# Two transformer layers: S5 plus stick-breaking attention, convolution, feed-forward, layer norms

A Trainium2 kernel in Tile, and a series of changes to it. Each change is traced through the code, then its result is given.

The kernel holds the residual stream as eight [128, 512] fp32 tiles `X` with features on partitions (tokens, once `residual()` has run), and runs large products on TensorE as three F32R matmuls over high and low parts. The mixer interleaves `qkv`, four `s5_quarter` steps, `gelu`, `glu` and four `attention` steps in the order of `ORDER`, with PSUM shared by the tags "mm", "z" and "av". Later pools serve the feed-forward blocks, the gated depthwise convolution and the layer norms, all but the last of which run over two column halves. `Weights` loads and splits weight chunks ahead of use through rotating slots. Tracked dependencies between tiles order the engines, and `Act` adds edges on ScalarE so that every table function runs behind the load of its own set.

## The inputs

The reference program's inputs, by name, type and shape:

~~~text
x: float32 [1, 512, 1024]
ln1_g: float32 [2, 1024]
ln1_b: float32 [2, 1024]
ln2_g: float32 [2, 1024]
ln2_b: float32 [2, 1024]
ffn_w1: float32 [2, 1024, 4096]
ffn_b1: float32 [2, 4096]
ffn_w2: float32 [2, 4096, 1024]
ffn_b2: float32 [2, 1024]
mix_w_in: float32 [1, 1024, 2048]
mix_b_in: float32 [1, 2048]
s5_lambda_re: float32 [1, 32, 64]
s5_lambda_im: float32 [1, 32, 64]
s5_log_dt: float32 [1, 32]
s5_b_re: float32 [1, 32, 64, 16]
s5_b_im: float32 [1, 32, 64, 16]
s5_c_re: float32 [1, 32, 16, 64]
s5_c_im: float32 [1, 32, 16, 64]
s5_d: float32 [1, 512]
s5_w_glu: float32 [1, 512, 1024]
s5_b_glu: float32 [1, 1024]
mix_w_out: float32 [1, 1024, 1024]
mix_b_out: float32 [1, 1024]
conv_w_pw1: float32 [1, 1024, 2048]
conv_b_pw1: float32 [1, 2048]
conv_w_dw: float32 [1, 31, 1024]
conv_b_dw: float32 [1, 1024]
conv_ln_g: float32 [1, 1024]
conv_ln_b: float32 [1, 1024]
conv_w_pw2: float32 [1, 1024, 1024]
conv_b_pw2: float32 [1, 1024]
~~~

## The kernel

This version passes the check below.

~~~python
import math
from contextlib import ExitStack
import concourse.bass as bass
import concourse.tile as tile
from concourse import mybir
from concourse.masks import make_identity
from concourse._compat import with_exitstack
F32 = mybir.dt.float32
F32R = mybir.dt.float32r
I32 = mybir.dt.int32
AF = mybir.ActivationFunctionType
ALU = mybir.AluOpType
PSUM = bass.MemoryType.PSUM
P = 128
T = 512
H = 256
D = 1024
KT = D // P
ALPHA = 4.0 ** 0.25
EPS = 1e-5
MAGIC = 12582912.0
LOG2E = 1.4426950408889634
LN2HI = 0.693359375
LN2LO = -2.12194440e-4
INV2PI = 0.15915494309189535
C1 = 6.28125
C2 = 0.0019350051879882812
C3 = 3.0199159819e-07
TWOPI = 6.2831850
GELU_C = 0.7978845608028654
GELU_A = 0.044715
CONV = 31
PE_TAPS = ((10,) * 6 + (12, 14), (10,) * 6 + (14, 14))
DBUFS = 6
SPLIT_TILES = 2
GLU_FIRST = True
FFN_BLOCKS = ((8, 8, 8, 8), (8, 8, 8, 4, 4))
LEAD = 5
MIX_BUFS = (3, 4, 1, 4, 3)
ORDER = "q0 s0 s1 q1 a0 s2 s3 q2 gelu a1 q3 a2 glu a3".split()
class Weights:
    def __init__(self, tc, ahead):
        self.tc, self.nc, self.ahead = tc, tc.nc, ahead
        self.slots, self.units, self.raw, self.urgent, self.fence = [], [], None, True, None
        self.done, self.got, self.chunk, self.ready = 0, 0, {}, {}
    def add_slots(self, pool, n):
        self.slots += [(pool, len(self.slots) + i) for i in range(n)]
    def prep_to(self, n):
        if self.urgent:
            with self.tc.high_priority():
                self._prep(n)
        else:
            self._prep(n)
    def _prep(self, n):
        nc = self.nc
        while self.done < min(n, len(self.units)):
            key, src, nk, ncol, off, width = self.units[self.done]
            if key not in self.chunk:
                raw = self.raw.tile([P, nk, width], F32, tag="raw", name=f"raw{self.done}", bufs=2)
                nc.sync.dma_start(raw, src)
                self.chunk[key] = raw
            raw = self.chunk[key][:, :, off : off + ncol]
            pool, s = self.slots[self.done % len(self.slots)]
            hi = pool.tile([P, nk, ncol], F32R, tag=f"whi{s}", name=f"whi{self.done}", bufs=1)
            lo = pool.tile([P, nk, ncol], F32R, tag=f"wlo{s}", name=f"wlo{self.done}", bufs=1)
            i0 = nc.scalar.copy(hi, raw).ins
            i1 = nc.vector.tensor_sub(lo, raw, hi.bitcast(F32)).ins
            if self.fence:
                self.tc.add_manual_dep(i0, self.fence[0], NOSYNC, reason="behind the layer norm")
                self.tc.add_manual_dep(i1, self.fence[1], NOSYNC, reason="behind the layer norm")
            self.ready[self.done] = (hi, lo)
            self.done += 1
    def next(self):
        self.prep_to(self.got + 1 + self.ahead)
        r = self.ready.pop(self.got)
        self.got += 1
        return r
def units_of(name, w, k0, nk, cols, width):
    ncol = 1024 // nk
    out = []
    for c in cols:
        base = c // width * width
        src = w[k0 * P : (k0 + nk) * P, base : base + width].rearrange("(k p) n -> p k n", p=P)
        out.append(((name, k0, base), src, nk, ncol, c - base, width))
    return out
SET = {AF.Sin: "trig_and_small", AF.Exp: "natural_log_exp_and_others", AF.Ln: "natural_log_exp_and_others",
       AF.Tanh: "sigmoid_and_others", AF.Sigmoid: "sigmoid_and_others", AF.Silu: "silu_and_others",
       AF.Abs_reciprocal_sqrt: "abs_reciprocal_sqrt_and_small"}
NOSYNC = mybir.DependencyInfo(mybir.DependencyClass.NoSync, mybir.DependencyReason.DATA)
class Act:
    def __init__(self, tc):
        self.tc, self.nc, self.cur, self.load, self.run = tc, tc.nc, None, None, []
    def __call__(self, out, in_, func, **kw):
        want = SET.get(func)
        if want is None:
            return self.nc.scalar.activation(out, in_, func, **kw).ins
        if want != self.cur:
            load = self.nc.scalar.preload_act_table_set(want).ins
            for name in self.run:
                self.tc.add_manual_dep(load, name, NOSYNC, reason="table set")
            self.cur, self.load, self.run = want, load, []
        ins = self.nc.scalar.activation(out, in_, func, **kw).ins
        self.tc.add_manual_dep(ins, self.load.name, NOSYNC, reason="table set")
        self.run.append(ins.name)
@with_exitstack
def kernel_body(ctx: ExitStack, tc: tile.TileContext, a: dict, out: bass.AP):
    nc = tc.nc
    act = Act(tc)
    V, S, G, PE = nc.vector, nc.scalar, nc.gpsimd, nc.tensor
    cst = ctx.enter_context(tc.tile_pool(name="cst", bufs=1))
    pgp = ctx.enter_context(tc.tile_pool(name="pgp", bufs=1))
    def const(shape, name, dt=F32):
        return cst.tile(shape, dt, tag=name, name=name)
    def page(name, dt=F32R):
        return pgp.tile([P, T], dt, tag="pg", name=name, bufs=24)
    X = [const([P, T], f"X{j}") for j in range(KT)]
    ident = const([P, P], "ident")
    make_identity(nc, ident)
    cf = const([P, P], "cf")
    ones = const([P, P], "ones")
    negs = const([P, P], "negs", F32R)
    tri = const([P, P], "tri", F32R)
    V.memset(ones, 1.0 / D)
    V.memset(cf, -1.0)
    V.tensor_copy(negs, cf)
    G.affine_select(cf, cf, pattern=[[-1, P]], compare_op=ALU.is_ge, fill=0.0, base=0, channel_multiplier=1)
    V.tensor_copy(tri, cf)
    cb = const([P, 2], "cb")
    V.memset(cb[:, 0:1], EPS)
    V.memset(cb[:, 1:2], math.pi / 2)
    eps_c, hpi_c = cb[:, 0:1], cb[:, 1:2]
    vecs = ["s5_b_glu", "mix_b_out", "ln1_g", "ln1_b", "ln2_g", "ln2_b", "ffn_b1", "ffn_b2",
            "conv_b_pw1", "conv_b_dw", "conv_ln_g", "conv_ln_b", "conv_b_pw2"]
    vrow, nrow = {}, 0
    for n in vecs:
        vrow[n] = nrow
        nrow += a[n].shape[0] * a[n].shape[1] // P
    PV = const([P, nrow], "PV")
    bq8 = const([P, 4], "bq8")
    PB = const([P, 16], "PB")
    def pv(n, i):
        if n == "mix_b_in":
            return PB[:, i : i + 1]
        return PV[:, vrow[n] + i : vrow[n] + i + 1]
    def split(hi, lo, src, eng=None):
        S.copy(hi, src)
        (eng or V).tensor_sub(lo, src, hi.bitcast(F32))
    def gemm(ps, w, ksl, xs, c0, c1, start=True, stop=True):
        hi, lo = w
        n = len(xs)
        for k in range(n):
            xh, xl = xs[k]
            for i, (u, v) in enumerate(((hi, xh), (hi, xl), (lo, xh))):
                PE.matmul(ps[:, c0:c1], u[:, k, ksl], v[:, c0:c1],
                          start=start and k == 0 and i == 0, stop=stop and k == n - 1 and i == 2)
    wpool = ctx.enter_context(tc.tile_pool(name="mw", bufs=1))
    mix = ExitStack()
    mps = mix.enter_context(tc.tile_pool(name="mps", bufs=2, space=PSUM))
    att = mix.enter_context(tc.tile_pool(name="att", bufs=2))
    s5 = mix.enter_context(tc.tile_pool(name="s5", bufs=1))
    w_in, w_glu, w_out = a["mix_w_in"][0], a["s5_w_glu"][0], a["mix_w_out"][0]
    units = units_of("u", w_in, 0, 8, range(0, 512, 128), 128)
    for o in ORDER:
        if o[0] == "q":
            for s in range(1, 4):
                units += units_of("qkv", w_in, 0, 8, [512 * s + 128 * int(o[1])], 128)
        elif o == "glu":
            for j in range(2):
                units += units_of("glu", w_glu, 0, 4, [256 * j], 256)
                units += units_of("glu", w_glu, 0, 4, [512 + 256 * j], 256)
    units += units_of("mo", w_out, 0, 4, range(0, D, 256), 256)
    def psum(tag, name, bufs):
        return mps.tile([P, T], F32, tag=tag, name=name, bufs=bufs)
    def mm(name):
        return psum("mm", name, MIX_BUFS[0])
    def zz(name):
        return psum("z", name, MIX_BUFS[1])
    def s5ps(name):
        return psum("z", name, MIX_BUFS[1])
    nat = s5.tile([96, P], F32, tag="nat", name="nat")
    V.memset(nat, 0.0)
    brow = s5.tile([16, P], F32, tag="brow", name="brow")
    S.dma_start(nat[0:16, :], a["s5_lambda_re"][0].rearrange("(r g) n -> r (g n)", g=2))
    S.dma_start(nat[16:32, :], a["s5_lambda_im"][0].rearrange("(r g) n -> r (g n)", g=2))
    nsm = s5.tile([96, 34], F32, tag="nsm", name="nsm")
    S.dma_start(nsm[32:48, 0:2], a["s5_log_dt"][0].rearrange("(r g) -> r g", g=2))
    S.dma_start(nsm[64:80, 0:32], a["s5_d"][0].rearrange("(r f) -> r f", f=32))
    S.dma_start(brow, a["mix_b_in"].rearrange("a (r f) -> (a r) f", f=P))
    V.tensor_copy(nat[32:48].rearrange("r (g n) -> r g n", g=2), nsm[32:48, 0:2].unsqueeze(2).broadcast_to([16, 2, 64]))
    V.tensor_copy(nat[64:80].rearrange("r (t f) -> r t f", t=4), nsm[64:80, 0:32].unsqueeze(1).broadcast_to([16, 4, 32]))
    xin = []
    with tc.high_priority():
        for j in range(KT):
            xt = att.tile([P, 4, P], F32, tag=("spt", "wt", "q", "k")[j % 4], name=f"xin{j}", bufs=(MIX_BUFS[3], MIX_BUFS[4], 2, 2)[j % 4])
            nc.sync.dma_start(xt, a["x"][0][:, P * j : P * (j + 1)].rearrange("(b p) f -> p b f", p=P))
            xin.append(xt)
    W = Weights(tc, 2)
    W.add_slots(wpool, 3)
    W.raw, W.units = s5, units
    W._prep(2)
    Braw = s5.tile([P, 2, 16, 16], F32, tag="Braw", name="Braw")
    Craw = [s5.tile([P, 4, P], F32, tag="sp", name=f"Craw{i}", bufs=6) for i in range(2)]
    for i, n in enumerate(("re", "im")):
        nc.sync.dma_start(Braw[:, i], a[f"s5_b_{n}"][0].rearrange("(r g) n q -> (g n) r q", g=2))
        csrc = a[f"s5_c_{n}"][0].rearrange("(i g) p n -> (g p) i n", i=4)
        for h in range(2):
            nc.sync.dma_start(Craw[i][:, :, h * 64 : (h + 1) * 64], csrc)
    rows = s5.tile([P, 2, P], F32, tag="sp", name="rows", bufs=6)
    V.memset(rows, 0.0)
    for n in vecs:
        src = a[n].rearrange("a (r f) -> (a r) f", f=P)
        r0, m = vrow[n], a[n].shape[0] * a[n].shape[1] // P
        done = 0
        while done < m:
            half, at = divmod(r0 + done, P)
            c = min(m - done, P - at)
            nc.sync.dma_start(rows[at : at + c, half, :], src[done : done + c])
            done += c
    parp = zz("parp")
    PE.transpose(parp[:, :96], nat, ident[:96, :96])
    PE.transpose(parp[:, 96:112], brow, ident[:16, :16])
    par = s5.tile([P, 96], F32, tag="par", name="par")
    V.tensor_copy(par, parp[:, :96])
    V.tensor_copy(PB, parp[:, 96:112])
    V.tensor_scalar(bq8, PB[:, 4:8], 0.125, None, op0=ALU.mult)
    xs = []
    for j in range(KT):
        ps = (mm if j % 2 else s5ps)(f"xT{j}")
        for b in range(4):
            last = PE.transpose(ps[:, b * P : (b + 1) * P], xin[j][:, b, :], ident).ins
        xh, xl = page(f"x0h{j}"), page(f"x0l{j}")
        split(xh, xl, ps)
        G.tensor_tensor(X[j], xh.bitcast(F32), xl.bitcast(F32), op=ALU.add)
        xs.append((xh, xl))
    Cd = s5.tile([P, 2, 16, 16], F32, tag="Cd", name="Cd")
    with tc.issue_after(last):
        for i in range(2):
            cp = zz(f"cp{i}")
            for b in range(4):
                PE.transpose(cp[:, b * P : (b + 1) * P], Craw[i][:, b, :], ident)
            cv = cp.rearrange("p (r g q) -> p r g q", g=2, q=16)
            for h in range(2):
                hp = slice(h * 64, h * 64 + 64)
                V.tensor_copy(Cd[hp, i], cv[hp, :, h, :])
    LR, LI, LDT, DD = par[:, 0:16], par[:, 16:32], par[:, 32:48], par[:, 64:80]
    cnt = [0]
    def small(w=16, dt=F32):
        cnt[0] += 1
        return s5.tile([P, w], dt, tag=f"sm{cnt[0]}", name=f"sm{cnt[0]}")
    def ts(o, x, s1, s2, op0, op1):
        V.tensor_scalar(o, x, s1, s2, op0=op0, op1=op1)
        return o
    def tt(o, x, y, op):
        V.tensor_tensor(o, x, y, op=op)
        return o
    def stt(o, x, s, y, op0, op1):
        V.scalar_tensor_tensor(o, x, s, y, op0=op0, op1=op1)
        return o
    def exps(x):
        xc = ts(small(), x, -87.0, 88.0, ALU.max, ALU.min)
        k = ts(small(), xc, LOG2E, MAGIC, ALU.mult, ALU.add)
        ts(k, k, MAGIC, None, ALU.subtract, ALU.bypass)
        r = stt(small(), k, -LN2HI, xc, ALU.mult, ALU.add)
        stt(r, k, -LN2LO, r, ALU.mult, ALU.add)
        s = ts(small(), r, 1.0 / math.factorial(8), None, ALU.mult, ALU.bypass)
        for n in range(7, 0, -1):
            stt(s, s, 1.0 / math.factorial(n), r, ALU.add, ALU.mult)
        ki = ts(small(16, I32), k, 127.0, 8388608.0, ALU.add, ALU.mult)
        p2 = ki.bitcast(F32)
        e = stt(small(), s, 1.0, p2, ALU.add, ALU.mult)
        m = tt(small(), s, p2, ALU.mult)
        em1 = stt(small(), p2, -1.0, m, ALU.add, ALU.add)
        return e, em1
    ts(LR, LR, -1e-4, None, ALU.min, ALU.bypass)
    dt, _ = exps(LDT)
    er, em1 = exps(tt(small(), LR, dt, ALU.mult))
    th = tt(small(), LI, dt, ALU.mult)
    kk = ts(small(), th, INV2PI, MAGIC, ALU.mult, ALU.add)
    ts(kk, kk, MAGIC, None, ALU.subtract, ALU.bypass)
    for c in (C1, C2, C3):
        stt(th, kk, -c, th, ALU.mult, ALU.add)
    sn, cs, ab = small(), small(), small()
    act(sn, th, AF.Sin, scale=0.5)
    act(ab, th, AF.Abs)
    act(cs, ab, AF.Sin, bias=hpi_c, scale=-0.5)
    t1 = tt(small(), er, sn, ALU.mult)
    mi = stt(small(), t1, 2.0, cs, ALU.mult, ALU.mult)
    tt(t1, t1, sn, ALU.mult)
    mr = stt(small(), t1, -2.0, em1, ALU.mult, ALU.add)
    d2, t2 = small(), small()
    tt(d2, LR, LR, ALU.mult)
    tt(t2, LI, LI, ALU.mult)
    tt(d2, d2, t2, ALU.add)
    V.reciprocal(d2, d2)
    cr, ci = small(), small()
    tt(cr, mr, LR, ALU.mult)
    tt(t2, mi, LI, ALU.mult)
    tt(cr, cr, t2, ALU.add)
    tt(cr, cr, d2, ALU.mult)
    tt(ci, mi, LR, ALU.mult)
    tt(t2, mr, LI, ALU.mult)
    tt(ci, ci, t2, ALU.subtract)
    tt(ci, ci, d2, ALU.mult)
    PW = s5.tile([P, 2, 5, 16], F32, tag="PW", name="PW")
    V.memset(PW[:, 0, 0, :], 1.0)
    V.memset(PW[:, 1, 0, :], 0.0)
    ts(PW[:, 0, 1, :], mr, 1.0, None, ALU.add, ALU.bypass)
    V.tensor_copy(PW[:, 1, 1, :], mi)
    def cmul(oR, oI, xR, xI, yR, yI, shape):
        m = [s5.tile(shape, F32, tag=f"cm{len(shape)}{i}", name="cm") for i in range(2)]
        tt(m[0], xR, yR, ALU.mult)
        tt(m[1], xI, yI, ALU.mult)
        oR(m[0], m[1])
        tt(m[0], xR, yI, ALU.mult)
        tt(m[1], xI, yR, ALU.mult)
        oI(m[0], m[1])
    def sub_to(o):
        return lambda x, y: tt(o, x, y, ALU.subtract)
    def add_to(o):
        return lambda x, y: tt(o, x, y, ALU.add)
    for k in (2, 3, 4):
        h = 1 if k < 4 else 2
        cmul(sub_to(PW[:, 0, k, :]), add_to(PW[:, 1, k, :]), PW[:, 0, k - h, :], PW[:, 1, k - h, :],
             PW[:, 0, h, :], PW[:, 1, h, :], [P, 16])
    EE = s5.tile([P, 2, 4, 16], F32, tag="EE", name="EE")
    crb, cib = cr.unsqueeze(1).broadcast_to([P, 4, 16]), ci.unsqueeze(1).broadcast_to([P, 4, 16])
    def rev(o, op):
        def f(x, y):
            for k in range(4):
                tt(o[:, 3 - k, :], x[:, k, :], y[:, k, :], op)
        return f
    cmul(rev(EE[:, 0], ALU.subtract), rev(EE[:, 1], ALU.add), PW[:, 0, 0:4, :], PW[:, 1, 0:4, :], crb, cib, [P, 4, 16])
    r4, u4, uh, ul = small(), small(), small(), small()
    tt(r4, er, er, ALU.mult)
    tt(r4, r4, r4, ALU.mult)
    ts(u4, th, 4.0 * INV2PI, None, ALU.mult, ALU.bypass)
    ts(kk, u4, MAGIC, MAGIC, ALU.add, ALU.subtract)
    tt(u4, u4, kk, ALU.subtract)
    ts(uh, u4, 4096.0, MAGIC, ALU.mult, ALU.add)
    ts(uh, uh, MAGIC, 1.0 / 4096.0, ALU.subtract, ALU.mult)
    tt(ul, u4, uh, ALU.subtract)
    cii = s5.tile([P, P], I32, tag="cii", name="cii")
    G.iota(cii, pattern=[[1, P]], base=0, channel_multiplier=0)
    cix = s5.tile([P, P], F32, tag="cix", name="cix")
    V.tensor_copy(cix, cii)
    def q4(x, q):
        return x[:, 4 * q : 4 * q + 4]
    def spage(name, tag="sp", bufs=6):
        return s5.tile([P, 4, P], F32, tag=tag, name=name, bufs=bufs)
    tabs = []
    for q in range(4):
        fa, fb, fr = spage(f"fa{q}"), spage(f"fb{q}"), spage(f"fr{q}")
        cb4 = cix.unsqueeze(1).broadcast_to([P, 4, P])
        V.tensor_tensor(fa, cb4, q4(uh, q).unsqueeze(2).broadcast_to([P, 4, P]), op=ALU.mult)
        V.tensor_tensor(fb, cb4, q4(ul, q).unsqueeze(2).broadcast_to([P, 4, P]), op=ALU.mult)
        ts(fr, fa, MAGIC, MAGIC, ALU.add, ALU.subtract)
        V.tensor_tensor(fa, fa, fr, op=ALU.subtract)
        V.tensor_tensor(fa, fa, fb, op=ALU.add)
        ts(fr, fa, MAGIC, MAGIC, ALU.add, ALU.subtract)
        V.tensor_tensor(fa, fa, fr, op=ALU.subtract)
        tc_, ts_ = spage(f"tc{q}", "tabc", 4), spage(f"ts{q}", "tabs", 4)
        act(ts_, fa, AF.Sin, scale=TWOPI)
        act(fb, fa, AF.Abs)
        act(tc_, fb, AF.Sin, bias=hpi_c, scale=-TWOPI)
        tabs.append((tc_, ts_))
    Gx = s5.tile([P, 2, 4, 4, 2, 16], F32, tag="Gx", name="Gx")
    Cx = s5.tile([P, 2, 4, 5, 2, 16], F32, tag="Cx", name="Cx")
    Tx = s5.tile([P, 4, P], F32, tag="Tx", name="Tx")
    Sx = s5.tile([P, 2, 4, P], F32, tag="Sx", name="Sx")
    for t_ in (Gx, Cx, Tx, Sx):
        V.memset(t_, 0.0)
    U = s5.tile([P, 16, P], F32, tag="U", name="U")
    vv = []
    def halves(o, op, neg=False):
        def f(x, y):
            for h in range(2):
                hp = slice(h * 64, h * 64 + 64)
                dst = o[hp, :, :, h, :]
                if neg:
                    stt(dst, x[hp], -1.0, y[hp], ALU.mult, op)
                else:
                    tt(dst, x[hp], y[hp], op)
        return f
    def s5_quarter(q):
        bR, bI = (q4(Braw[:, i], q).unsqueeze(2).broadcast_to([P, 4, 4, 16]) for i in range(2))
        eR, eI = (EE[:, i, :, 4 * q : 4 * q + 4].rearrange("p t r -> p r t").unsqueeze(3).broadcast_to([P, 4, 4, 16])
                  for i in range(2))
        cmul(halves(Gx[:, 0], ALU.subtract), halves(Gx[:, 1], ALU.add), eR, eI, bR, bI, [P, 4, 4, 16])
        cR, cI = (q4(Cd[:, i], q).unsqueeze(2).broadcast_to([P, 4, 5, 16]) for i in range(2))
        pR, pI = (PW[:, i, :, 4 * q : 4 * q + 4].rearrange("p t r -> p r t").unsqueeze(3).broadcast_to([P, 4, 5, 16])
                  for i in range(2))
        cmul(halves(Cx[:, 0], ALU.subtract), halves(Cx[:, 1], ALU.subtract, True), pR, pI, cR, cI, [P, 4, 5, 16])
        gt = []
        for i in range(2):
            gp = s5ps(f"gp{q}{i}")
            for r in range(4):
                PE.transpose(gp[:, r * P : (r + 1) * P], Gx[:, i, r].rearrange("p t g q -> p (t g q)"), ident)
            g_ = spage(f"gt{q}{i}", f"gt{i}", 1)
            S.copy(g_, gp.rearrange("p (r c) -> p r c", r=4))
            gt.append(g_)
        tp = s5ps(f"tp{q}")
        for r in range(4):
            for t in range(4):
                for i in range(2):
                    PE.matmul(tp[32 * t : 32 * t + 32, r * P + 32 * t : (r + 1) * P],
                              Gx[:, i, r, 3].rearrange("p g q -> p (g q)"),
                              Cx[:, i, r, 0 : 4 - t].rearrange("p t g q -> p (t g q)"),
                              start=i == 0, stop=i == 1, tile_position=(0, 32 * t))
        tpv = tp.rearrange("p (r c) -> p r c", r=4)
        for t in range(4):
            pp = slice(32 * t, 32 * t + 32)
            V.tensor_copy(Tx[pp, :, 32 * t :], tpv[pp, :, 32 * t :])
        co, si = tabs[q]
        vR, vI = s5ps(f"vR{q}"), s5ps(f"vI{q}")
        for r in range(4):
            PE.matmul(vR[:, r * P : (r + 1) * P], gt[0][:, r], U[:, 4 * q + r], start=True, stop=True)
        for r in range(4):
            PE.matmul(vI[:, r * P : (r + 1) * P], gt[1][:, r], U[:, 4 * q + r], start=True, stop=True)
        vRv, vIv = (x.rearrange("p (r c) -> p r c", r=4) for x in (vR, vI))
        m1, m2, m3, m4 = (spage(f"m{k}{q}") for k in range(4))
        tt(m1, vRv, co, ALU.mult)
        tt(m4, vRv, si, ALU.mult)
        tt(m2, vIv, si, ALU.mult)
        tt(m3, vIv, co, ALU.mult)
        G.tensor_tensor(m1, m1, m2, op=ALU.add)
        G.tensor_tensor(m3, m3, m4, op=ALU.subtract)
        for r in range(4):
            rb = r4[:, 4 * q + r : 4 * q + r + 1].broadcast_to([P, P])
            V.tensor_tensor_scan(m2[:, r], rb, m1[:, r], 0.0, op0=ALU.mult, op1=ALU.add)
            V.tensor_tensor_scan(m4[:, r], rb, m3[:, r], 0.0, op0=ALU.mult, op1=ALU.add)
        n1, n2 = spage(f"n1{q}"), spage(f"n2{q}")
        tt(m1, m2, co, ALU.mult)
        G.tensor_tensor(n1, m4, si, op=ALU.mult)
        tt(m3, m4, co, ALU.mult)
        G.tensor_tensor(n2, m2, si, op=ALU.mult)
        tt(Sx[:, 0, :, 1:], m1[:, :, : P - 1], n1[:, :, : P - 1], ALU.subtract)
        tt(Sx[:, 1, :, 1:], m3[:, :, : P - 1], n2[:, :, : P - 1], ALU.add)
        yp = s5ps(f"yp{q}")
        for r in range(4):
            o = yp[:, r * P : (r + 1) * P]
            PE.matmul(o, Tx[:, r], U[:, 4 * q + r], start=True, stop=False)
            for i in range(2):
                PE.matmul(o, Cx[:, i, r, 1:5].rearrange("p t g q -> p (t g q)"), Sx[:, i, r], start=False, stop=i == 1)
        for r in range(4):
            stt(U[:, 4 * q + r], U[:, 4 * q + r], DD[:, 4 * q + r : 4 * q + r + 1], yp[:, r * P : (r + 1) * P], ALU.mult, ALU.add)
        vv.append(U[:, 4 * q : 4 * q + 4])
    def in_proj(tile_i, name):
        w = W.next()
        ps = mm(name)
        gemm(ps, w, slice(0, P), xs, 0, T)
        return ps, pv("mix_b_in", tile_i)
    u0 = mm("u0")
    gemm(u0, W.next(), slice(0, P), xs, 0, T)
    Ud = [tc.dram_tile([P, T], F32, name=f"Ud{j}") for j in range(4)]
    for j in range(4):
        ps, b = in_proj(j, f"u{j}") if j else (u0, pv("mix_b_in", 0))
        up = att.tile([P, T], F32, tag="wt", name=f"ue{j}", bufs=MIX_BUFS[4])
        act(up.rearrange("p (t c) -> p c t", t=4), ps.rearrange("p (c t) -> p c t", t=4), AF.Identity, bias=b)
        nc.sync.dma_start(Ud[j], up)
        for t in range(4):
            nc.sync.dma_start(U[32 * t : 32 * t + 32, 4 * j : 4 * j + 4, :],
                              Ud[j].rearrange("(r f) (t c) -> t f r c", r=4, t=4)[t])
    pvp = zz("pvp")
    for i in range(2):
        PE.transpose(pvp[:, i * P : (i + 1) * P], rows[:, i, :], ident)
    V.tensor_copy(PV, pvp[:, :nrow])
    def qkv(p):
        r = []
        for s, n in enumerate("qkv"):
            ps, b = in_proj(4 + 4 * s + p, f"{n}{p}")
            t_ = att.tile([P, T], F32, tag=n, name=f"{n}{p}")
            if s == 0:
                act(t_, ps, AF.Identity, bias=bq8[:, p : p + 1], scale=0.125)
            else:
                act(t_, ps, AF.Identity, bias=b)
            r.append(t_)
        return r
    cat = [None] * KT
    def attention(p, q_, k_, v_):
        vps = zz(f"vt{p}")
        for b in range(4):
            PE.transpose(vps[:, b * P : (b + 1) * P], v_[:, b * P : (b + 1) * P], ident)
        vt = att.tile([P, 4, P], F32, tag="vt", name=f"vt{p}")
        V.tensor_copy(vt, vps.rearrange("p (b c) -> p b c", b=4))
        av = psum("av", f"av{p}", MIX_BUFS[2])
        for h in range(2):
            R = slice(64 * h, 64 * h + 64)
            sps = {}
            for kb in range(3, -1, -1):
                N, c0, nm = T - P * kb, P * kb, f"{p}{h}{kb}"
                z = zz(f"z{nm}")
                PE.matmul(z[:, :N], k_[R, c0 : c0 + P], q_[R, c0:], start=True, stop=True)
                sp = att.tile([P, T], F32, tag="spt", name=f"sp{nm}", bufs=MIX_BUFS[3])[:, :N]
                act(sp, z[:, :N], AF.Abs)
                act(sp, sp, AF.Exp, scale=-1.0)
                act(sp, sp, AF.Ln, bias=1.0)
                stt(sp, z[:, :N], 0.0, sp, ALU.max, ALU.add)
                G.affine_select(sp[:, :P], sp[:, :P], pattern=[[1, P]], compare_op=ALU.is_gt, fill=0.0,
                                base=0, channel_multiplier=-1)
                hi = att.tile([P, N], F32R, tag=f"sh{kb}", name=f"sh{nm}", bufs=1)
                lo = att.tile([P, N], F32R, tag=f"sl{kb}", name=f"sl{nm}", bufs=1)
                V.tensor_copy(hi, sp)
                V.tensor_sub(lo, sp, hi.bitcast(F32))
                sps[kb] = (hi, lo)
                for k2 in range(3, kb - 1, -1):
                    for i in range(2):
                        PE.matmul(z[:, P * (k2 - kb) : N], tri if k2 == kb else negs, sps[k2][i],
                                  start=False, stop=k2 == kb and i == 1, skip_group_check=True)
                w_ = att.tile([P, T], F32, tag="wt", name=f"w{nm}", bufs=MIX_BUFS[4])[:, :N]
                act(w_, z[:, :N], AF.Exp)
                G.affine_select(w_[:, :P], w_[:, :P], pattern=[[1, P]], compare_op=ALU.is_gt, fill=0.0,
                                base=0, channel_multiplier=-1)
                PE.matmul(av[R, c0:], vt[:, kb, R], w_, start=kb == 3, stop=kb == 0, skip_group_check=True)
        ch, cl = page(f"ch{p}"), page(f"cl{p}")
        split(ch, cl, av)
        cat[4 + p] = (ch, cl)
    ys = []
    def gelu():
        Yd = [tc.dram_tile([P, T], F32, name=f"Yd{j}") for j in range(4)]
        for q in range(4):
            g1 = spage(f"g1{q}")
            act(g1, vv[q], AF.Square)
            ts(g1, g1, GELU_A, 1.0, ALU.mult, ALU.add)
            tt(g1, g1, vv[q], ALU.mult)
            act(g1, g1, AF.Tanh, scale=GELU_C)
            stt(g1, g1, 1.0, vv[q], ALU.add, ALU.mult)
            for t in range(4):
                nc.sync.dma_start(Yd[q].rearrange("(r f) (t c) -> t f r c", r=4, t=4)[t], g1[32 * t : 32 * t + 32])
            yf = att.tile([P, T], F32, tag="wt", name=f"yf{q}", bufs=MIX_BUFS[4])
            nc.sync.dma_start(yf, Yd[q])
            yh, yl = page(f"yh{q}"), page(f"yl{q}")
            act(yh, yf, AF.Copy, scale=0.5)
            stt(yl, yf, 0.5, yh.bitcast(F32), ALU.mult, ALU.subtract)
            ys.append((yh, yl))
    def glu():
        for j in range(2):
            wv, wg = W.next(), W.next()
            for i in range(2):
                m, sl = 2 * j + i, slice(i * P, (i + 1) * P)
                pg_, pv_ = mm(f"gg{m}"), mm(f"gv{m}")
                gemm(pg_, wg, sl, ys, 0, T)
                gemm(pv_, wv, sl, ys, 0, T)
                sg = spage(f"sg{m}").rearrange("p r c -> p (r c)")
                act(sg, pg_, AF.Sigmoid, bias=pv("s5_b_glu", 4 + m))
                o = spage(f"go{m}").rearrange("p r c -> p (r c)")
                stt(sg, pv_, pv("s5_b_glu", m), sg, ALU.add, ALU.mult)
                V.tensor_copy(o.rearrange("p (c t) -> p t c", t=4), sg.rearrange("p (t c) -> p t c", t=4))
                ch, cl = page(f"gh{m}"), page(f"gl{m}")
                split(ch, cl, o)
                cat[m] = (ch, cl)
    hq = {}
    for o in ORDER:
        if o[0] == "q":
            hq[o[1]] = qkv(int(o[1]))
        elif o[0] == "a":
            attention(int(o[1]), *hq[o[1]])
        elif o[0] == "s":
            s5_quarter(int(o[1]))
        elif o == "gelu":
            gelu()
        else:
            glu()
    def accum(nps, xk, name, ncol, first=True, cols=((0, T),)):
        nj = ncol // P
        ws = []
        for c0, c1 in cols:
            for j in range(KT):
                if len(ws) <= j // nj:
                    ws.append(W.next())
                ps = nps(f"ac{name}{c0}{j}")
                gemm(ps, ws[j // nj], slice((j % nj) * P, (j % nj + 1) * P), xk, c0, c1)
                x = X[j][:, c0:c1]
                if first:
                    stt(x, x, ALPHA, ps[:, c0:c1], ALU.mult, ALU.add)
                else:
                    tt(x, x, ps[:, c0:c1], ALU.add)
    accum(mm, cat[0:4], "mo", 256)
    mix.close()
    wp2 = ctx.enter_context(tc.tile_pool(name="w2", bufs=1))
    hid = ctx.enter_context(tc.tile_pool(name="hid", bufs=1))
    nps_ = ctx.enter_context(tc.tile_pool(name="nps", bufs=6, space=PSUM))
    sps_ = ctx.enter_context(tc.tile_pool(name="stp", bufs=2, space=PSUM))
    HALVES = ((0, H), (H, T))
    PAD = CONV - 1
    def nps(name):
        return nps_.tile([P, T], F32, tag="n", name=name)
    def stp(name):
        return sps_.tile([P, T], F32, tag="st", name=name)
    def hpage(name, dt=F32R, w=T):
        return hid.tile([P, PAD + T + 2], dt, tag="hid", name=name, bufs=16)[:, :w]
    def tmp(name, dt=F32):
        return hid.tile([P, T], dt, tag="tmp", name=name, bufs=8)
    def new_x(name):
        return [(page(f"{name}h{j}"), page(f"{name}l{j}")) for j in range(KT)]
    units = units_of("mo", w_out, 4, 4, range(0, D, 256), 512)
    for layer in range(2):
        if layer:
            for j in range(0, D, 128):
                units += units_of("pw1", a["conv_w_pw1"][0], 0, 8, [j], 256)
                units += units_of("pw1", a["conv_w_pw1"][0], 0, 8, [D + j], 256)
            units += units_of("pw2", a["conv_w_pw2"][0], 0, 8, range(0, D, 128), 256)
        k0 = 0
        for nb in FFN_BLOCKS[layer]:
            units += units_of(f"f1{layer}", a["ffn_w1"][layer], 0, 8, range(k0 * P, (k0 + nb) * P, 128), 256)
            if layer == 0:
                units += units_of("f20", a["ffn_w2"][0], k0, nb, range(0, D, 1024 // nb), 256 if nb == 8 else 512)
            else:
                for c in (0, 512):
                    for k in range(k0, k0 + nb, 2):
                        units += units_of("f21", a["ffn_w2"][1], k, 2, [c], 512)
            k0 += nb
    W.add_slots(wp2, 5)
    W.raw, W.urgent, W.ahead = wp2, False, 5
    W.units += units
    class LN:
        def __init__(self, name):
            self.n, self.s = name, {}
        def add(self, j, ys, c0, c1):
            if j == 1:
                self.s[c0] = tmp(f"s{self.n}{c0}")[:, c0:c1]
            if j:
                G.tensor_tensor(self.s[c0], ys[0][:, c0:c1] if j == 1 else self.s[c0], ys[j][:, c0:c1], op=ALU.add)
        def colmean(self, src, c0, c1, nm):
            ps = stp(f"{nm}p{self.n}{c0}")[:, c0:c1]
            PE.matmul(ps, ones, src, start=True, stop=True)
            return ps
        def norm(self, ys, c0, c1):
            mu = self.colmean(self.s[c0], c0, c1, "m")
            q = None
            for j, y in enumerate(ys):
                tt(y[:, c0:c1], y[:, c0:c1], mu, ALU.subtract)
                sq = tmp(f"sq{self.n}{c0}{j}")[:, c0:c1]
                act(sq, y[:, c0:c1], AF.Square)
                if q is not None:
                    (G if j < 5 else V).tensor_tensor(q, q, sq, op=ALU.add)
                q = q if q is not None else sq
            var = self.colmean(q, c0, c1, "v")
            r, t_ = tmp(f"r{self.n}{c0}")[:, c0:c1], tmp(f"t{self.n}{c0}")[:, c0:c1]
            rsqrt(r, t_, var)
            return r
    def rsqrt(r, t_, var):
        act(r, var, AF.Abs_reciprocal_sqrt, bias=eps_c)
        stt(t_, var, EPS, r, ALU.add, ALU.mult)
        tt(t_, t_, r, ALU.mult)
        stt(r, t_, -3.0, r, ALU.add, ALU.mult)
    def ln_to_x(ln, c0, c1, g, b, xs):
        r = ln.norm(X, c0, c1)
        for j in range(KT):
            y, (xh, xl) = X[j][:, c0:c1], (t_[:, c0:c1] for t_ in xs[j])
            stt(y, y, pv(g[0], g[1] + j), r, ALU.mult, ALU.mult)
            bj = pv(b[0], b[1] + j)
            la = act(xh, y, AF.Identity, bias=bj)
            lv = V.scalar_tensor_tensor(xl, y, bj, xh.bitcast(F32), op0=ALU.add, op1=ALU.subtract).ins
        W.fence = (la.name, lv.name)
    def res_bias(name, b, nxt):
        o = const([P, KT], name)
        stt(o, PV[:, vrow[b[0]] + b[1] : vrow[b[0]] + b[1] + KT], ALPHA,
            PV[:, vrow[nxt[0]] + nxt[1] : vrow[nxt[0]] + nxt[1] + KT], ALU.mult, ALU.add)
        return o
    def tail(nps, xk, ln, bias):
        n = len(xk)
        nj = KT // n
        ws = [W.next() for _ in range(n)]
        for c0, c1 in HALVES:
            for j in range(KT):
                ps = nps(f"tl{ln.n}{c0}{j}")
                gemm(ps, ws[j // nj], slice((j % nj) * P, (j % nj + 1) * P), xk, c0, c1)
                if bias is None:
                    tt(X[j][:, c0:c1], ps[:, c0:c1], X[j][:, c0:c1], ALU.add)
                else:
                    stt(X[j][:, c0:c1], ps[:, c0:c1], bias[:, j : j + 1], X[j][:, c0:c1], ALU.add, ALU.add)
                ln.add(j, X, c0, c1)
            yield c0, c1
    def lead(n, xs, name):
        held = [(W.next(), nps(f"{name}{i}")) for i in range(n)]
        for c0, c1 in HALVES:
            for w, ps in held:
                gemm(ps, w, slice(0, P), xs, c0, c1)
        W.fence = None
        return [ps for _, ps in held]
    def ffn1(layer, bi, k0, nb, xs, fps):
        first = lead(LEAD, xs, f"fl{layer}") if k0 == 0 else []
        hs = []
        for i in range(nb):
            m = k0 + i
            if i < len(first):
                ps = first[i]
            else:
                ps = fps(f"f{layer}{m}")
                gemm(ps, W.next(), slice(0, P), xs, 0, T)
            r = tmp(f"fr{layer}{m}")
            act(r, ps, AF.Relu, bias=pv("ffn_b1", 32 * layer + m))
            tt(r, r, r, ALU.mult)
            pg_ = page if (i < 4) == (bi % 2 == 0) else hpage
            hh, hl = pg_(f"hh{layer}{m}"), pg_(f"hl{layer}{m}")
            split(hh, hl, r)
            hs.append((hh, hl))
        return hs
    rb = [const([P, KT], "rb0"), res_bias("rb1", ("ln1_b", 0), ("ffn_b2", 0)), res_bias("rb2", ("ln2_b", 0), ("conv_b_pw2", 0))]
    for n in ("ln1_g", "ln2_g", "conv_ln_g"):
        c = PV[:, vrow[n] : vrow[n] + a[n].shape[0] * KT]
        ts(c, c, -0.5, None, ALU.mult, ALU.bypass)
    V.tensor_copy(rb[0], PV[:, vrow["mix_b_out"] : vrow["mix_b_out"] + KT])
    ln, xs = LN("a"), None
    for c0, c1 in tail(nps, cat[4:8], ln, rb[0]):
        xs = xs or new_x("x1")
        ln_to_x(ln, c0, c1, ("ln1_g", 0), ("ln1_b", 0), xs)
    k0 = 0
    for bi, nb in enumerate(FFN_BLOCKS[0]):
        hs = ffn1(0, bi, k0, nb, xs, nps)
        if bi < len(FFN_BLOCKS[0]) - 1:
            accum(nps, hs, f"f0{bi}", 1024 // nb, bi == 0)
        k0 += nb
    ln, xs = LN("b"), None
    for c0, c1 in tail(nps, hs, ln, rb[1]):
        xs = xs or new_x("x2")
        ln_to_x(ln, c0, c1, ("ln2_g", 0), ("ln2_b", 0), xs)
    wdw = hid.tile([P, KT, CONV], F32, tag="wdw", name="wdw")
    for f in range(2):
        wn = tmp(f"wn{f}")[:CONV]
        nc.sync.dma_start(wn, a["conv_w_dw"][0][:, f * T : (f + 1) * T])
        ps = stp(f"wd{f}")
        for i in range(4):
            PE.transpose(ps[:, i * 32 : i * 32 + CONV], wn[:, i * P : (i + 1) * P], ident[:CONV, :CONV])
        V.tensor_copy(wdw[:, 4 * f : 4 * f + 4, :], ps[:, :P].rearrange("p (i t) -> p i t", t=32)[:, :, :CONV])
    wdh = hid.tile([P, KT, CONV], F32R, tag="wdh", name="wdh")
    wdl = hid.tile([P, KT, CONV], F32, tag="wdl", name="wdl")
    V.tensor_copy(wdh, wdw)
    V.tensor_sub(wdl, wdw, wdh.bitcast(F32))
    acc = [None] * KT
    hps = [None] * KT
    cps = [None] * KT
    first = lead(4, xs, "pl")
    def glu_tile(j, c0=0, c1=T):
        if c0 == 0:
            if j < 2:
                ps[j] = first[2 * j : 2 * j + 2]
            else:
                ws[j], ps[j] = (W.next(), W.next()), (nps(f"pv{j}"), nps(f"pg{j}"))
            hps[j] = hpage(f"hp{j}", F32, PAD + T), hpage(f"hph{j}", F32R, PAD + T), hpage(f"hpl{j}", F32R, PAD + T)
        vps, gps = ps[j]
        if j >= 2:
            gemm(vps, ws[j][0], slice(0, P), xs, c0, c1)
            gemm(gps, ws[j][1], slice(0, P), xs, c0, c1)
        sg = tmp(f"csg{j}{c0}")
        act(sg[:, c0:c1], gps[:, c0:c1], AF.Sigmoid, bias=pv("conv_b_pw1", 8 + j))
        hp, hh, hl = hps[j]
        p0 = PAD + c0 if c0 else 0
        if c0 == 0:
            V.memset(hp[:, :PAD], 0.0)
        stt(hp[:, PAD + c0 : PAD + c1], vps[:, c0:c1], pv("conv_b_pw1", j), sg[:, c0:c1], ALU.add, ALU.mult)
        split(hh[:, p0 : PAD + c1], hl[:, p0 : PAD + c1], hp[:, p0 : PAD + c1])
    def taps_pe(j, c0=0, c1=T):
        _, hh, hl = hps[j]
        if c0 == 0:
            cps[j] = nps(f"cv{j}")
        n = PE_TAPS[c0 > 0][j]
        for t in range(n):
            dh = hid.tile([P, P], F32R, tag="dh", name=f"dh{j}{t}", bufs=DBUFS)
            dl = hid.tile([P, P], F32R, tag="dl", name=f"dl{j}{t}", bufs=DBUFS)
            act(dh, ident, AF.Copy, scale=wdh.bitcast(F32)[:, j, t : t + 1])
            act(dl, ident, AF.Copy, scale=wdl[:, j, t : t + 1])
            for i, (u, v) in enumerate(((dh, hh), (dh, hl), (dl, hh))):
                PE.matmul(cps[j][:, c0:c1], u, v[:, t + c0 : t + c1], start=t == 0 and i == 0, stop=t == n - 1 and i == 2)
    def taps_dve(j, c0=0, c1=T):
        hp = hps[j][0]
        if c0 == 0:
            acc[j] = page(f"cy{j}", F32), hpage(f"cz{j}", F32)
        y, z = (x[:, c0:c1] for x in acc[j])
        t = CONV - 1
        act(y, hp[:, t + c0 : t + c1], AF.Identity, bias=pv("conv_b_dw", j), scale=wdw[:, j, t : t + 1])
        t = CONV - 2
        act(z, hp[:, t + c0 : t + c1], AF.Copy, scale=wdw[:, j, t : t + 1])
        for i, t in enumerate(range(CONV - 3, PE_TAPS[c0 > 0][j] - 1, -1)):
            o = (y, z)[i % 2]
            stt(o, hp[:, t + c0 : t + c1], wdw[:, j, t : t + 1], o, ALU.mult, ALU.add)
        tt(y, y, z, ALU.add)
        tt(y, y, cps[j][:, c0:c1], ALU.add)
    ln = LN("c")
    n = KT - SPLIT_TILES
    cs_, ws, ps = None, [None] * KT, [None] * KT
    glu_tile(0)
    glu_tile(1)
    taps_pe(0)
    for j in range(n):
        if j + 2 < KT:
            glu_tile(j + 2, 0, T if j + 2 < n else H)
        if j + 1 < n:
            taps_pe(j + 1)
        taps_dve(j)
        for c0, c1 in HALVES:
            ln.add(j, [x and x[0] for x in acc], c0, c1)
    for c0, c1 in HALVES:
        for j in range(n, KT):
            taps_pe(j, c0, c1)
        for j in range(n, KT):
            taps_dve(j, c0, c1)
            ln.add(j, [x and x[0] for x in acc], c0, c1)
        if c0 == 0 and GLU_FIRST:
            for j in range(n, KT):
                glu_tile(j, H, T)
        ys = [x[0] for x in acc]
        r = ln.norm(ys, c0, c1)
        if c0 == 0 and not GLU_FIRST:
            for j in range(n, KT):
                glu_tile(j, H, T)
        cs_ = cs_ or new_x("cs")
        for j in range(KT):
            y = ys[j][:, c0:c1]
            tt(y, y, r, ALU.mult)
            act(y, y, AF.Silu, bias=pv("conv_ln_b", j), scale=pv("conv_ln_g", j))
            split(cs_[j][0][:, c0:c1], cs_[j][1][:, c0:c1], y)
    for j in range(KT):
        act(X[j], X[j], AF.Identity, bias=rb[2][:, j : j + 1], scale=ALPHA)
    ln, xs = LN("d"), None
    for c0, c1 in tail(nps, cs_, ln, None):
        xs = xs or new_x("x3")
        ln_to_x(ln, c0, c1, ("ln1_g", 8), ("ln1_b", 8), xs)
    XT = [None] * KT
    def residual():
        for j in range(KT):
            G.tensor_tensor(X[j], xs[j][0].bitcast(F32), xs[j][1].bitcast(F32), op=ALU.add)
            act(X[j], X[j], AF.Identity, bias=pv("ffn_b2", 8 + j), scale=ALPHA)
        for f in range(2):
            pss = [nps(f"xt{b}{f}") for b in range(4)]
            for b in range(4):
                for i in range(4):
                    PE.transpose(pss[b][:, i * P : (i + 1) * P], X[4 * f + i][:, b * P : (b + 1) * P], ident)
            for b in range(4):
                XT[2 * b + f] = X[4 * f + b]
                S.copy(X[4 * f + b], pss[b])
    def ffn2_tok(ps, hs, b, ws, f):
        nk = len(hs)
        for k in range(nk):
            hh, hl = (t_[:, b * P : (b + 1) * P] for t_ in hs[k])
            wh, wl = (t_[:, k % 2, :] for t_ in ws[k // 2])
            for i, (u, v) in enumerate(((hh, wh), (hl, wh), (hh, wl))):
                PE.matmul(ps, u, v, start=k == 0 and i == 0, stop=k == nk - 1 and i == 2)
    k0 = 0
    for bi, nb in enumerate(FFN_BLOCKS[1]):
        hs = ffn1(1, bi, k0, nb, xs, stp)
        if bi == 0:
            residual()
        if bi < len(FFN_BLOCKS[1]) - 1:
            for f in range(2):
                pss = [nps(f"g{bi}{f}{b}") for b in range(4)]
                for k in range(0, nb, 2):
                    wh, wl = W.next()
                    for b in range(4):
                        for kk in range(2):
                            hh, hl = (t_[:, b * P : (b + 1) * P] for t_ in hs[k + kk])
                            for i, (u, v) in enumerate(((hh, wh), (hl, wh), (hh, wl))):
                                PE.matmul(pss[b], u, v[:, kk, :], start=k + kk == 0 and i == 0,
                                          stop=k + kk == nb - 1 and i == 2)
                for b in range(4):
                    tt(XT[2 * b + f], XT[2 * b + f], pss[b], ALU.add)
        k0 += nb
    gb = []
    for i, n in enumerate(("ln2_g", "ln2_b")):
        for f in range(2):
            t_ = page(f"gb{i}{f}", F32)
            nc.sync.dma_start(t_, a[n][1:2, f * T : (f + 1) * T].broadcast_to([P, T]))
            gb.append(t_)
    ws = [[W.next() for _ in range(2)] for _ in range(2)]
    for b in range(4):
        st = hid.tile([P, 2, 6], F32, tag="bst", name=f"bst{b}", bufs=2)
        mv = hid.tile([P, 4], F32, tag="bmv", name=f"bmv{b}", bufs=2)
        for f in range(2):
            ps = nps(f"h{b}{f}")
            ffn2_tok(ps, hs, b, ws[f], f)
            tt(XT[2 * b + f], XT[2 * b + f], ps, ALU.add)
            V.bn_stats(st[:, f, :], XT[2 * b + f])
        V.bn_aggr(mv[:, 0:2], st)
        r, t_ = mv[:, 2:3], mv[:, 3:4]
        rsqrt(r, t_, mv[:, 1:2])
        ts(r, r, -0.5, None, ALU.mult, ALU.bypass)
        for f in range(2):
            y = XT[2 * b + f]
            ts(y, y, mv[:, 0:1], r, ALU.subtract, ALU.mult)
            tt(y, y, gb[f], ALU.mult)
            (G if f else V).tensor_tensor(y, y, gb[2 + f], op=ALU.add)
            nc.sync.dma_start(out[0][b * P : (b + 1) * P, T * f : T * (f + 1)], y)
_INS = ["x", "ln1_g", "ln1_b", "ln2_g", "ln2_b", "ffn_w1", "ffn_b1", "ffn_w2", "ffn_b2", "mix_w_in", "mix_b_in",
        "s5_lambda_re", "s5_lambda_im", "s5_log_dt", "s5_b_re", "s5_b_im", "s5_c_re", "s5_c_im", "s5_d", "s5_w_glu",
        "s5_b_glu", "mix_w_out", "mix_b_out", "conv_w_pw1", "conv_b_pw1", "conv_w_dw", "conv_b_dw", "conv_ln_g",
        "conv_ln_b", "conv_w_pw2", "conv_b_pw2"]
def kernel(**inputs):
    import numpy as _np
    import concourse.bacc as _bacc
    import concourse.tile as _tile
    from concourse import mybir as _mybir
    from concourse.bass_utils import run_bass_kernel_spmd as _run
    nc = _bacc.Bacc("TRN2", target_bir_lowering=False, num_devices=1)
    arrays, args = {}, {}
    for name in _INS:
        v = _np.ascontiguousarray(inputs[name])
        arrays[f"in_{name}_dram"] = v
        args[name] = nc.dram_tensor(f"in_{name}_dram", v.shape, _mybir.dt.from_np(v.dtype), kind="ExternalInput").ap()
    o = nc.dram_tensor("out_0_dram", (1, 512, 1024), _mybir.dt.float32, kind="ExternalOutput").ap()
    with _tile.TileContext(nc) as tc:
        kernel_body(tc, args, o)
    r = _run(nc, [arrays], core_ids=[0])
    return r.results[0]["out_0_dram"]
~~~

## The check

Each version is built for the chip and then run in the instruction-level simulator with its race detector on. The run must end, and the outputs must be finite and agree with the reference within bounds. A version can fail by a data race (a PSUM bank conflict among them), a semaphore race, a deadlock, NaN or inf, wrong values, a read of memory that it has not written, or a refusal by the build. The simulator fills memory that was never written with NaN and refuses most reads of bytes that still belong to an earlier tile. Tile gives a tile its slot at its first write; tiles of one tag take their slots in the order in which the code first writes them, while other ready work may be reordered; a deadlock over slots is found when the kernel is built.

## Change 1, to the kernel above

~~~diff
--- before.py
+++ after.py
@@ -529,8 +529,7 @@
             yf = att.tile([P, T], F32, tag="wt", name=f"yf{q}", bufs=MIX_BUFS[4])
             nc.sync.dma_start(yf, Yd[q])
             yh, yl = page(f"yh{q}"), page(f"yl{q}")
-            act(yh, yf, AF.Copy, scale=0.5)
-            stt(yl, yf, 0.5, yh.bitcast(F32), ALU.mult, ALU.subtract)
+            split(yh, yl, yf)
             ys.append((yh, yl))
     def glu():
         for j in range(2):
~~~

In `gelu()`, the pair `act(yh, yf, AF.Copy, scale=0.5)` and `stt(yl, yf, 0.5, ...)` is replaced by `split(yh, yl, yf)`. Two things are to be checked: whether the factor of one half in the tanh form of GELU is applied somewhere between `g1` and the `ys` that `glu()` multiplies, and whether `yh` and `yl` add up to the value that `yf` holds.

With v for `vv[q]`, the lines from `act(g1, vv[q], AF.Square)` to `tt(g1, g1, vv[q], ALU.mult)` leave v + 0.044715·v³ in `g1`. `act(g1, g1, AF.Tanh, scale=GELU_C)` follows, and `stt(g1, g1, 1.0, vv[q], ALU.add, ALU.mult)` gives (1 + tanh)·v. The tanh form of GELU is half of that. The DMAs through `Yd[q]` into `yf` only reorder elements, and both `gemm` calls in `glu()` take `ys` unscaled. No line applies the half: for v = 1, `ys` carries 1.682 where GELU is 0.841.

In `split`, `S.copy(hi, src)` rounds `yf` into `yh`, and the subtraction puts the remainder into `yl`. The pair therefore adds up to `yf`, which is the doubled value.

`glu()` then forms the gate as sigmoid(2·Wg·y + b) and the value as 2·Wv·y + b, with y the GELU. `accum(mm, cat[0:4], "mo", 256)` adds the product of that result with `w_out` to `ALPHA` times `X`, beside the correctly scaled attention part in `cat[4:8]`. The layer norm rescales the whole sum and cannot undo one wrong term, so `out` carries wrong values.

Verdict: it gives wrong values.

Result: the version gave wrong values.

~~~text
output 0 (1, 512, 1024): relative error 1.035e-01 (under 2e-2 is asked for); farthest at (0, 53, 313): 1.3185386657714844 for 0.809823215007782
~~~

## Change 2, to the kernel above

~~~diff
--- before.py
+++ after.py
@@ -522,15 +522,17 @@
             act(g1, vv[q], AF.Square)
             ts(g1, g1, GELU_A, 1.0, ALU.mult, ALU.add)
             tt(g1, g1, vv[q], ALU.mult)
-            act(g1, g1, AF.Tanh, scale=GELU_C)
-            stt(g1, g1, 1.0, vv[q], ALU.add, ALU.mult)
+            ts(g1, g1, -50.0, None, ALU.max, ALU.bypass)
+            act(g1, g1, AF.Exp, scale=-2.0 * GELU_C)
+            ts(g1, g1, 1.0, None, ALU.add, ALU.bypass)
+            V.reciprocal(g1, g1)
+            tt(g1, g1, vv[q], ALU.mult)
             for t in range(4):
                 nc.sync.dma_start(Yd[q].rearrange("(r f) (t c) -> t f r c", r=4, t=4)[t], g1[32 * t : 32 * t + 32])
             yf = att.tile([P, T], F32, tag="wt", name=f"yf{q}", bufs=MIX_BUFS[4])
             nc.sync.dma_start(yf, Yd[q])
             yh, yl = page(f"yh{q}"), page(f"yl{q}")
-            act(yh, yf, AF.Copy, scale=0.5)
-            stt(yl, yf, 0.5, yh.bitcast(F32), ALU.mult, ALU.subtract)
+            split(yh, yl, yf)
             ys.append((yh, yl))
     def glu():
         for j in range(2):
@@ -541,7 +543,10 @@
                 gemm(pg_, wg, sl, ys, 0, T)
                 gemm(pv_, wv, sl, ys, 0, T)
                 sg = spage(f"sg{m}").rearrange("p r c -> p (r c)")
-                act(sg, pg_, AF.Sigmoid, bias=pv("s5_b_glu", 4 + m))
+                ts(sg, pg_, pv("s5_b_glu", 4 + m), -80.0, ALU.add, ALU.max)
+                act(sg, sg, AF.Exp, scale=-1.0)
+                ts(sg, sg, 1.0, None, ALU.add, ALU.bypass)
+                V.reciprocal(sg, sg)
                 o = spage(f"go{m}").rearrange("p r c -> p (r c)")
                 stt(sg, pv_, pv("s5_b_glu", m), sg, ALU.add, ALU.mult)
                 V.tensor_copy(o.rearrange("p (c t) -> p t c", t=4), sg.rearrange("p (t c) -> p t c", t=4))
~~~

The change computes the GELU and the GLU gate through `AF.Exp`, an add and `V.reciprocal`, in place of `AF.Tanh` and `AF.Sigmoid`, and fills `yh` and `yl` by `split`. Two things are to be checked: whether `g1` equals the full GELU without a later factor of one half, and whether the clamps at -50.0 and -80.0 keep each `AF.Exp` finite without altering the results beyond the bounds.

After `tt(g1, g1, vv[q], ALU.mult)`, `g1` holds u = v + 0.044715·v³. The Exp has scale -2·`GELU_C`, and the add, reciprocal and product with `vv[q]` give v / (1 + exp(-2·`GELU_C`·u)). Since 1 + tanh(z) equals 2·sigmoid(2z), this is 0.5·v·(1 + tanh(`GELU_C`·u)), the whole GELU. `split(yh, yl, yf)` then stores `yf` unscaled as a high part and its remainder, so `glu()` gets GELU once.

The bound -50.0 limits the exponent to 50 · 1.5958 = 79.8, and exp(79.8) is about 4.5e34, below fp32's 3.4e38. It acts only for v under about -9.7, where the result has a magnitude near 1e-34 in place of a still smaller one. In the gate, `ts(sg, pg_, pv("s5_b_glu", 4 + m), -80.0, ALU.add, ALU.max)` limits the exponent to 80, so the Exp gives at most 5.5e34 and the reciprocal at least 1.8e-35. For large positive inputs the Exp goes to 0 and the reciprocal to 1. All values stay finite and the gate equals the sigmoid far inside the bound.

Verdict: it passes the check.

Result: the version passed the check.

## Change 3, on top of change 2

~~~diff
--- before.py
+++ after.py
@@ -543,10 +543,7 @@
                 gemm(pg_, wg, sl, ys, 0, T)
                 gemm(pv_, wv, sl, ys, 0, T)
                 sg = spage(f"sg{m}").rearrange("p r c -> p (r c)")
-                ts(sg, pg_, pv("s5_b_glu", 4 + m), -80.0, ALU.add, ALU.max)
-                act(sg, sg, AF.Exp, scale=-1.0)
-                ts(sg, sg, 1.0, None, ALU.add, ALU.bypass)
-                V.reciprocal(sg, sg)
+                act(sg, pg_, AF.Sigmoid, bias=pv("s5_b_glu", 4 + m))
                 o = spage(f"go{m}").rearrange("p r c -> p (r c)")
                 stt(sg, pv_, pv("s5_b_glu", m), sg, ALU.add, ALU.mult)
                 V.tensor_copy(o.rearrange("p (c t) -> p t c", t=4), sg.rearrange("p (t c) -> p t c", t=4))
~~~

The change returns the GLU gate to one `AF.Sigmoid` on `pg_` and leaves the GELU in its `AF.Exp` and `V.reciprocal` form. Two things are to be checked: whether the table loads that `Act` places keep each `AF.Sigmoid` and each neighbouring `AF.Exp` under its own set, and whether `sg` holds the sigmoid of `pg_` plus its bias when `stt` multiplies by it.

`Act` issues a load only when `SET` names another set than `self.cur`. It ties the load behind every name in `self.run`, and ties each activation whose function `SET` lists behind `self.load`. In `ORDER`, `gelu`, `a1` and `a2` use `AF.Exp` and `AF.Ln`, both in "natural_log_exp_and_others". The first `AF.Sigmoid` in `glu()` loads "sigmoid_and_others" behind all of them, and the four gates follow it. The first `AF.Exp` of `a3` reloads the earlier set behind those four. ScalarE's queue is strict FIFO, as the Trainium skill's page "PSUM — Partial Sum Buffer" states, so each function finds its own set active.

`act(sg, pg_, AF.Sigmoid, bias=pv("s5_b_glu", 4 + m))` computes the function of `pg_` plus column 4 + m, with the default scale. The next `stt` reads that `sg`, a tracked read after write, and forms (`pv_` + column m) · `sg`. The `ys` behind both products hold v / (1 + exp(-2·`GELU_C`·u)), with v for `vv[q]` and u for v + 0.044715·v³. That is the whole GELU, and `split` keeps its scale. The gated product is the intended one.

Verdict: it passes the check.

Result: the version passed the check.

## Change 4, to the kernel above

~~~diff
--- before.py
+++ after.py
@@ -36,7 +36,8 @@
 GLU_FIRST = True
 FFN_BLOCKS = ((8, 8, 8, 8), (8, 8, 8, 4, 4))
 LEAD = 5
-MIX_BUFS = (3, 4, 1, 4, 3)
+ATT = "sB0 sC sA0 wB0 wA0 sB1 wC wB1 sA1 wA1"
+MIX_BUFS = (3, 4, 1, 3, 3)
 ORDER = "q0 s0 s1 q1 a0 s2 s3 q2 gelu a1 q3 a2 glu a3".split()
 class Weights:
     def __init__(self, tc, ahead):
~~~

The change adds a module constant `ATT` and lowers the fourth entry of `MIX_BUFS` from 4 to 3, leaving `attention` as printed. Two things are to be checked: whether three slots of tag "spt" serve the `xin` tiles and every `sp` tile without a wait that cannot end, and whether the steps named in `ATT` agree with whatever code reads that string.

The `xin` loop gives tag "spt" to j = 0 and 4, two of three slots, and the transposes into `xT0` and `xT4` read them last, ahead of any attention step. Each key block in `attention` then first writes one `sp` in `act(sp, z[:, :N], AF.Abs)` and last reads it in `V.tensor_sub(lo, sp, hi.bitcast(F32))`, before the next `sp` is made. A fourth `sp` waits for the subtraction of the first. That subtraction can wait for the single slot `sl{kb}`, held by the previous head until its step kb = 0 has run its products. That step needs only `sp` tiles earlier in the code. Every wait leads back to earlier code, so no circle forms. The tag shrinks from 8,192 to 6,144 bytes per partition.

`ATT` is named only in its own assignment. `attention` takes its order from `for h in range(2)` and `for kb in range(3, -1, -1)`, and the mixer from `for o in ORDER`, both as before the diff. The string selects no step, so every product and value is the one that the kernel above computes.

Verdict: it passes the check.

Result: the version passed the check.
